# A change to a kernel

A Trainium2 kernel in raw Bass. Each change is traced through the code before it is run; then its result is given, and at the end why.

## The inputs

From the reference program:

~~~python
D_MODEL = 1024
BATCH = 1
SEQ = 256
DEPTH = 2
CTX_LEN = 256
GRID_W = 64
N_MOD = 9
D_FF = 2816
FFN_RES = 0.5
POOL_WIDTH = 256
POOL_WINDOWS = (2, 4, 8, 16)
POOL_GROUP = POOL_WIDTH // 4
DN_HEADS = 4
DN_DK = 64
DN_DV = 64
DN_CONV = 5
DN_CHUNK = 64
DN_QK = DN_HEADS * DN_DK
DN_VW = DN_HEADS * DN_DV
DN_CONV_CH = 2 * DN_QK + DN_VW
ATT_HEADS = 8
ATT_KV = 2
ATT_GROUP = ATT_HEADS // ATT_KV
ATT_HD = 64
ATT_BLOCK = 128
ROPE_BASE = 10000.0
N_BRANCH = 3
MIX_WIDTH = POOL_WIDTH + DN_VW + ATT_HEADS * ATT_HD
IN_SPLITS = (POOL_WIDTH, DN_CONV_CH, DN_VW, 4 * DN_HEADS,
             ATT_HEADS * ATT_HD, ATT_KV * ATT_HD, ATT_KV * ATT_HD, N_BRANCH * D_MODEL)
IN_COLS = POOL_WIDTH + DN_CONV_CH + DN_VW + 4 * DN_HEADS + ATT_HEADS * ATT_HD + 2 * ATT_KV * ATT_HD + N_BRANCH * D_MODEL
kernel_name = "hybrid_pool_deltanet_gqa_prefix_dit"
F32 = jnp.float32
_drawn_inputs = setup_inputs
def setup_inputs(seed: int = 0) -> dict:
    key = jax.random.key(seed)
    ks = iter(jax.random.split(key, 40))
    D = D_MODEL
    nrm = lambda shape, scale: jax.random.normal(next(ks), shape, F32) * scale
    gain = lambda shape: 1.0 + nrm(shape, 0.02)
    a_log = jnp.log(jax.random.uniform(next(ks), (DEPTH, 2, DN_HEADS), F32, 1.0, 16.0))
    dt = jnp.exp(jax.random.uniform(next(ks), (DEPTH, 2, DN_HEADS), F32, np.log(1e-3), np.log(1e-1)))
    dt_bias = dt + jnp.log(-jnp.expm1(-dt))
    w_branch = jnp.concatenate([nrm((DEPTH, POOL_WIDTH, D), POOL_WIDTH ** -0.5),
                                nrm((DEPTH, DN_VW, D), DN_VW ** -0.5),
                                nrm((DEPTH, ATT_HEADS * ATT_HD, D), (ATT_HEADS * ATT_HD) ** -0.5)], axis=1)
    return {
        "x": nrm((BATCH, SEQ, D), 1.0),
        "c": nrm((BATCH, D), 1.0),
        "ctx": nrm((BATCH, CTX_LEN, D), 1.0),
        "c_ctx": nrm((D,), 1.0),
        "w_ada": nrm((DEPTH, D, N_MOD * D), 0.5 * D ** -0.5),
        "b_ada": nrm((DEPTH, N_MOD * D), 0.02),
        "norm_ffn1": gain((DEPTH, D)),
        "w_ffn1_in": nrm((DEPTH, D, 2 * D_FF), D ** -0.5),
        "w_ffn1_out": nrm((DEPTH, D_FF, D), D_FF ** -0.5),
        "norm_mix": gain((DEPTH, D)),
        "w_in": nrm((DEPTH, D, IN_COLS), D ** -0.5),
        "pool_w": nrm((DEPTH, 4, POOL_GROUP, POOL_GROUP), POOL_GROUP ** -0.5),
        "pool_scale": gain((DEPTH, POOL_WIDTH)),
        "dn_conv": nrm((DEPTH, DN_CONV, DN_CONV_CH), DN_CONV ** -0.5),
        "dn_a_log": a_log,
        "dn_dt_bias": dt_bias,
        "dn_norm": gain((DEPTH, DN_DV)),
        "q_norm": gain((DEPTH, ATT_HD)),
        "k_norm": gain((DEPTH, ATT_HD)),
        "w_branch": w_branch,
        "w_out": nrm((DEPTH, D, D), D ** -0.5),
        "norm_ffn2": gain((DEPTH, D)),
        "w_ffn2_in": nrm((DEPTH, D, 2 * D_FF), D ** -0.5),
        "w_ffn2_out": nrm((DEPTH, D_FF, D), D_FF ** -0.5),
        "norm_final": gain((D,)),
    }
def setup_inputs(seed=0):
    import zlib
    import numpy as np
    out = dict(_drawn_inputs(seed))
    spreads = {}
    factors = {'norm_ffn1': 8.0,
     'norm_mix': 8.0,
     'pool_scale': 8.0,
     'dn_norm': 8.0,
     'q_norm': 8.0,
     'k_norm': 8.0,
     'norm_ffn2': 8.0,
     'norm_final': 2.794}
    for name, (base, spread) in spreads.items():
        noise = np.random.default_rng([zlib.crc32(name.encode()), seed]).standard_normal(out[name].shape)
        drawn = base * np.exp(spread * noise) if base else spread * noise
        out[name] = __import__('jax').numpy.asarray(drawn.astype(out[name].dtype))
    for name, factor in factors.items():
        out[name] = (out[name] * factor).astype(out[name].dtype)
    return out
~~~

## The kernel

This version passes the check below. Parts that the changes do not touch are left out, as marked.

~~~python
from contextlib import ExitStack
import numpy as np
import concourse.bass as bass
from concourse import mybir
F32 = mybir.dt.float32
F32R = mybir.dt.float32r
ACT = mybir.ActivationFunctionType
ALU = mybir.AluOpType
AXX = mybir.AxisListType.X
P = 128
D = 1024
KD = D // P
LAT, CTX = 256, 256
TOK = LAT + CTX
TT = TOK // P
DEPTH = 2
FF = 2816
KF = FF // P
# ... lines 19 to 21 left out
HD = 64
# ... lines 23 to 26 left out
ADA = N_MOD * KD
OFF_POOL, OFF_QKV, OFF_Z, OFF_BA, OFF_AQ, OFF_AK, OFF_AV, OFF_GATE = 0, 256, 1024, 1280, 1296, 1808, 1936, 2064
CHUNKS = ((0, 6), (6, 12), (12, 17), (17, 22))
N_FFN = 2 * KF + 4 * KD
N_PROJ = 16
N_MIX = N_PROJ + 4 * KD + KD
FFN_BASE = (0, N_FFN + N_MIX, 2 * N_FFN + N_MIX, 3 * N_FFN + 2 * N_MIX)
MIX_BASE = (N_FFN, 3 * N_FFN + N_MIX)
FFN_STAGE = (0, 2, 3, 5)
# ... lines 36 to 41 stand in the diff
ADA_BASE = (0, KF + KD, 2 * KF + KD + 1)
assert 2 * sum(ADA_ROUNDS) == ADA_REST
# ... lines 44 to 47 left out
N_GATE = 3 * KD
GATE_BLOCK, BRANCH_BLOCK = N_PROJ, N_PROJ + N_GATE
NORM_POINTS, DELTA_POINTS, LAST_POINTS = 9, 2 * (8 + 8), 3
def gate_plan(l):
    plan = [2 * i for i in range(NORM_POINTS)]
    plan += [2 * NORM_POINTS + (2, 4)[l] * i for i in range(NAT[l] + 1)]
    rest = N_GATE * KD - plan[-1] - 6 * LAST_POINTS
# ... lines 55 to 62 left out
C_ID, C_SWAP, C_HEADS = 0, 128, 256
# ... lines 64 to 68 left out
def build_program(nc, a):
    with ExitStack() as ctx:
        def sb(name, shape, dt=F32, at=ctx):
            return at.enter_context(nc.sbuf_tensor(name, shape, dt))
        def sem(name):
            return ctx.enter_context(nc.semaphore(name))
        class Signal:
            def __init__(self, name, *per_layer):
                self.sem = sem(name)
                self.before = [sum(per_layer[:i]) for i in range(len(per_layer))]
            def at(self, layer, n):
                return self.before[layer] + n
# ... lines 81 to 83 left out
        h_hi = sb("h_hi", [P, KD, TOK], F32R)
        h_lo = sb("h_lo", [P, KD, TOK], F32R)
        with ExitStack() as s:
            raw = sb("raw", [P, RING, KD * P], at=s)
        w_lo = sb("w_lo", [P, RING, KD * P], F32R)
        w_hi = sb("w_hi", [P, RING, KD * P], F32R)
        ada = sb("ada", [P, 2, KD * P])
        buf_a = sb("buf_a", [P, 2, TOK])
        buf_b = sb("buf_b", [P, 2, TOK])
        rms = sb("rms", [P, TOK])
        inv = sb("inv", [P, TOK])
# ... lines 95 to 100 left out
        ones = sb("ones", [P, P])
        eps_col = sb("eps_col", [P, 1])
# ... lines 103 to 110 left out
        mod = sb("mod", [P, DEPTH, ADA, 2])
        gain = sb("gain", [P, DEPTH, 3, KD, 2])
        ident = consts[:, C_ID:C_ID + P]
# ... lines 114 to 126 left out
            a_hi = sb("a_hi", [P, KF, TOK], F32R, at=s)
            a_lo = sb("a_lo", [P, KF, TOK], F32R, at=s)
# ... lines 129 to 136 left out
        v_nat = sb("v_nat", [P, TT, P], at=s)
        pool_nat = sb("pool_nat", [P, TT, 2 * P], at=s)
        pool_mats = sb("pool_mats", [P, 2, 4, LAT], at=s)
        pooled = sb("pooled", [P, 2, 2, LAT], at=s)
        prob = sb("prob", [P, 2, TOK], at=s)
        probT = sb("probT", [P, 2, TOK], at=s)
# ... lines 143 to 183 left out
        ps = ctx.enter_context(nc.psum_tensor("ps", [P, 8, 512], F32))
# ... lines 185 to 199 left out
        s_mods = sem("mods_ready")
        s_hi = sem("w_hi_ready")
        s_lo = sem("w_lo_ready")
# ... lines 203 to 208 stand in the diff
        s_mask = sem("masks_loaded")
        s_gst = [sem(f"gate_sums_stored{i}") for i in range(2)]
        s_gld = [sem(f"gate_sums_loaded{i}") for i in range(4)]
        s_x = sem("x_loaded")
        s_sum = sem("sum_ready")
        s_rt = sem("root_ready")
        s_inv = sem("inverse_root_ready")
        s_bc = sem("inverse_root_spread")
        s_t = sem("scaled_ready")
        s_hhi = sem("h_hi_ready")
        s_h = sem("h_ready")
        s_fin = sem("final_ready")
# ... lines 221 to 224 left out
        s_down = sem("down_added")
        s_act = sem("act_chain")
# ... lines 227 to 233 left out
        evac = Signal("projection_taken", N_PROJ, N_PROJ)
# ... lines 235 to 239 left out
        hin = Signal("head_inverse_roots_ready", 2, 2)
        hbc = Signal("head_roots_spread", 9 + 2, 9 + 2)
# ... lines 242 to 247 stand in the diff
        pl4 = Signal("pool_out", 2, 1)
        sco = Signal("scores_ready", *NAT)
# ... lines 250 to 301 left out
        mg = Signal("merged", KD, KD)
# ... lines 303 to 308 stand in the diff
        def halves(n):
            return [(i, slice(i * LAT, (i + 1) * LAT)) for i in range(n // LAT)]
        def tile_ready(s, k):
            if s == 0:
                return s_x, 16
# ... lines 314 to 319 stand in the diff
            return 2 * TT * i if i < 5 else 2 * TT * 5 + 2 * n_lat(l) * (i - 5)
        def n_lat(l):
# ... lines 322 to 327 stand in the diff
            return ((1, 3, 3), (4, 5, 5))[l][which]
        @block.sync
        def _(sp):
# ... lines 331 to 334 left out
            def load(j, b, src, cols=KD * P, wait=True):
                if wait:
                    sp.wait_ge(s_pe, b - RING + 1)
                sp.dma_start(raw[:, j, 0:cols], src).then_inc(s_raw[j], 16)
            def ffn(f):
                b0 = FFN_BASE[f]
                def up(it, wait=True):
                    for j in range(4):
                        load(j, b0 + 4 * it + j, a["w_up"][f, 4 * it + j], wait=wait)
# ... lines 344 to 397 left out
        def _(pool):
            pool.memset(ones[:, :], 1.0).then_inc(s_set, 1)
            pool.memset(eps_col[:, :], EPS).then_inc(s_set, 1)
            pool.memset(one_col[:, :], 1.0).then_inc(s_set, 1)
            chain = [0]
            def link(ins):
                chain[0] += 1
                ins.then_inc(s_pool, 1)
                pool.wait_ge(s_pool, chain[0])
            def square(s, n, k):
                pool.wait_ge(*tile_ready(s, k))
                xk = x[:, k, 0:n]
                if k == 0:
                    link(pool.tensor_tensor(buf_a[:, 0, 0:n], xk, xk, ALU.mult))
# ... lines 412 to 424 stand in the diff
                pool.dma_start(c_wide[:, :, :], a["c_rows"].rearrange("(o s) n -> o s n", o=1)
                               .to_broadcast([P, 2, D])).then_inc(s_wide, 16)
# ... lines 427 to 431 left out
            def mixer_pool(l):
                def gates(p):
                    for g in gates_finished(l, p):
                        n = GATE_BLOCK + g + 2
                        pool.wait_ge(s_hi, MIX_BASE[l] + n + 1)
# ... lines 437 to 509 left out
        def _(act):
            chain = [0]
            def link(ins):
                chain[0] += 1
                ins.then_inc(s_act, 1)
                act.wait_ge(s_act, chain[0])
# ... lines 516 to 529 left out
            def cast(j, cols=KD * P):
                return act.activation(w_hi[:, j % RING, 0:cols], raw[:, j, 0:cols], ACT.Copy)
            def landed(j, base, it=0):
                act.wait_ge(s_raw[j], 16 * (base // RING + 1) + 16 * it)
            def norm(s, l, which, n):
                def casts(lo, hi):
# ... lines 536 to 546 stand in the diff
                    casts(0, 2)
# ... lines 548 to 560 stand in the diff
                                              scale=gain[:, l, which, k, i:i + 1])
                    link(last)
# ... lines 563 to 568 stand in the diff
                def finish(q, j):
                    def silu():
                        act.wait_ge(s_pe, b0 + 2 * q + 1)
                        act.activation(buf_a[:, j, 0:n], ps[:, 2 * j, 0:n], ACT.Silu).then_inc(s_silu, 1)
                    def upper():
                        act.wait_ge(s_mul, p0 + q + 1)
                        act.activation(a_hi[:, q, 0:n], buf_b[:, j, 0:n], ACT.Copy).then_inc(s_ahi, 1)
                    return silu, upper
                def pair(q, j, it=0):
                    silu, upper = finish(q - 1, 1 - j)
# ... lines 579 to 584 left out
                def down(i, j):
                    k0, k1 = CHUNKS[j]
                    landed(j, b0 + 2 * KF, i)
                    cast(j, (k1 - k0) * P).then_inc(s_hi, 1)
# ... lines 589 to 593 left out
                silu, upper = finish(KF - 2, 0)
# ... lines 595 to 598 left out
                silu, upper = finish(KF - 1, 1)
# ... lines 600 to 606 left out
            def mixer_act(l):
                b0, no = MIX_BASE[l], (TOK, LAT)[l]
                act.wait_ge(s_mixw, 16 * (l + 1))
# ... lines 610 to 616 stand in the diff
                        else:
                            act.wait_ge(pads.sem, pads.at(l, 1))
                        ins = act.activation(pre[:, n % 2, :, 2:2 + LAT],
# ... lines 620 to 635 stand in the diff
                def gates(p):
                    for g in gates_finished(l, p):
                        act.wait_ge(s_pe, b0 + GATE_BLOCK + g + 1)
                        if l or g >= 2:
                            act.wait_ge(s_gst[g % 2], 16 * (N_GATE // 2 * l + g // 2))
# ... lines 641 to 650 stand in the diff
                        act.activation(qkvT[:, j, :], conv[:, j % 2, :], ACT.Silu).then_inc(qkv.sem, 1)
                    if n == N_PROJ:
                        take(N_PROJ - 1)
# ... lines 654 to 660 left out
                act.activation(g_abs[:, :, :], g_log[:, :, :], ACT.Ln, bias=one_col[:, 0:1]).then_inc(gact.sem, 1)
# ... lines 662 to 788 left out
        def _(vec):
            chain = [0]
            def link(ins):
                chain[0] += 1
                ins.then_inc(s_vec, 1)
                vec.wait_ge(s_vec, chain[0])
            def modulations(l, g0, g1):
# ... lines 796 to 811 left out
                for which in range(3):
# ... lines 813 to 818 left out
                    link(vec.scalar_tensor_tensor(
                        gain[:, l, which, :, :], mod[:, l, (3 * which + 1) * KD:(3 * which + 2) * KD, :], 1.0,
                        vecs[:, l, g:g + KD].rearrange("p (t o) -> p t o", o=1).to_broadcast([P, KD, 2]),
                        ALU.add, ALU.mult))
                vec.engine_nop().then_inc(s_mods, 1)
            def norm(s, n, final=False):
# ... lines 825 to 852 stand in the diff
                                  w_hi[:, j % RING, 0:cols].bitcast(F32), ALU.subtract).then_inc(s_lo, 1)
            def add_to_x(k, bank, n, l, which):
                for i, cols in halves(n):
                    last = vec.scalar_tensor_tensor(x[:, k, cols], ps[:, bank, cols],
                                                    mod[:, l, (3 * which + 2) * KD + k, i:i + 1], x[:, k, cols],
                                                    ALU.mult, ALU.add)
                return last
            def ffn(f):
                n, l, which = n_tok(f), f // 2, 2 * (f % 2)
                b0, p0 = FFN_BASE[f], f * KF
                def multiply(q, j):
                    vec.wait_ge(s_pe, b0 + 2 * q + 2)
# ... lines 865 to 894 left out
                def down(i, m):
                    k0, k1 = CHUNKS[m]
                    lower(m, bd + 4 * i + m, (k1 - k0) * P)
# ... lines 898 to 939 left out
                with vec.Fori(1, KD // 2) as it:
                    turn(it, 0)
# ... lines 942 to 947 stand in the diff
                b0, no = MIX_BASE[l], (TOK, LAT)[l]
# ... lines 949 to 951 left out
                vec.tensor_tensor(ba_lo[:, :], ba_raw[:, :], ba_hi[:, :].bitcast(F32),
                                  ALU.subtract).then_inc(bal.sem, 1)
                def convolve(j):
                    vec.wait_ge(evac.sem, evac.at(l, j + 1))
                    if j >= 2:
                        vec.wait_ge(qkv.sem, qkv.at(l, j - 1))
                    dst = conv[:, j % 2, :].rearrange("p (s n) -> p s n", s=2)
                    for i in range(TAPS):
# ... lines 960 to 963 left out
                        elif i < TAPS - 1:
                            link(vec.scalar_tensor_tensor(dst, src, w, dst, ALU.mult, ALU.add))
# ... lines 966 to 972 stand in the diff
                        vec.tensor_copy(ba[:, :, :], ps[:, 6, 0:TT * 16].rearrange("p (t n) -> p t n", t=TT)
# ... lines 974 to 976 left out
                        vec.tensor_tensor(gdt[:, :, :], ba[:, :, 8:16],
                                          ba_rows[:, 0:8].rearrange("p (o n) -> p o n", o=1)
                                          .to_broadcast([P, TT, 8]), ALU.add).then_inc(gab.sem, 1)
# ... lines 980 to 1174 left out
                for i in range(KD):
                    vec.wait_ge(s_pe, bm + i + 1)
# ... lines 1177 to 1180 left out
                    vec.tensor_tensor(buf_b[:, 0, 0:no], rms[:, 0:no], g[:, 2], ALU.add).then_inc(mg.sem, 1)
                    if i == 0:
                        vec.wait_ge(s_lo, bm + 2)
                    lower((i + 2) % RING, bm + i + 2)
                    vec.wait_ge(mhi.sem, mhi.at(l, i + 1))
# ... lines 1186 to 1196 stand in the diff
                    vec.wait_ge(s_first[2 + t // (KD // 2)], 16)
                for i in range(2):
# ... lines 1199 to 1217 left out
        def _(pe):
            def ada_tile(t, w):
                for k in range(KD):
                    last = pe.matmul(mod_ps[:, t, :], w[:, k * P:(k + 1) * P], c_act[:, k, :],
                                     start=(k == 0), stop=(k == KD - 1))
                last.then_inc(s_adad, 1)
# ... lines 1224 to 1228 left out
                    ada_tile(t, ada_first[:, t, :])
            def norm(s, n):
# ... lines 1231 to 1238 stand in the diff
                    ins = pe.matmul(ps[:, 6, t:t + 1], buf_b[:, 1, cols], ones[:, 0:1], start=False, stop=True)
# ... lines 1240 to 1270 stand in the diff
                    pe.wait_ge(s_h, KD * s + k + 1)
                    for m in range(2):
                        ins = products(ps[:, m, 0:n], h_hi, h_lo, m, k, k, n, k == 0, k == KD - 1)
                        if k == KD - 1:
                            ins.then_inc(s_pe, 1)
            def ffn(f):
                n, s = n_tok(f), FFN_STAGE[f]
                b0, p0 = FFN_BASE[f], f * KF
# ... lines 1279 to 1286 stand in the diff
                        up(2 * it + j, j)
                def down(it, j):
                    i = 2 * it + j
                    if not (f == 0 and isinstance(it, int)):
                        pe.wait_ge(s_down, KD * f + i - 1)
                    for m, (k0, k1) in enumerate(CHUNKS):
                        if isinstance(it, int) and i == 0:
                            pe.wait_ge(s_alo, p0 + k1)
                        pe.wait_ge(s_lo, b0 + 2 * KF + 4 * i + m + 1)
                        for k in range(k0, k1):
                            ins = products(ps[:, 4 + j, 0:n], a_hi, a_lo, m, k - k0, k, n, k == 0, k == KF - 1)
# ... lines 1298 to 1309 stand in the diff
                    for k in range(KD):
                        wh, wl = ba_hi[:, k * 16:(k + 1) * 16], ba_lo[:, k * 16:(k + 1) * 16]
                        pe.matmul(out, h_hi[:, k, cols], wh, start=(k == 0), stop=False)
# ... lines 1313 to 1323 stand in the diff
                        g, k = divmod(c, KD)
                        b = b0 + GATE_BLOCK + g
                        if k == 0:
                            pe.wait_ge(s_lo, b + 1)
# ... lines 1328 to 1332 left out
                        if k == KD - 1:
                            ins.then_inc(s_pe, 1)
# ... lines 1335 to 1356 left out
                pe.wait_ge(evac.sem, evac.at(l, N_PROJ))
# ... lines 1358 to 1361 left out
                for i in range(9):
                    spread(i, TOK if i < 5 else no, 0)
                    if i - 1 >= 4:
                        rotate(i - 1)
# ... lines 1366 to 1371 stand in the diff
                    for g in range(4):
                        r = slice((g % 2) * HD, (g % 2 + 1) * HD)
# ... lines 1374 to 1560 left out
                for i in range(KD):
                    if i >= 2:
                        pe.wait_ge(mg.sem, mg.at(l, i - 1))
                    pe.wait_ge(s_lo, bm + i + 1)
                    for k in range(KD):
                        bank, lo, hi = (0, 0, 1) if k < 2 else (1, 2, 3) if k < 4 else (2, 4, 7)
                        ins = products(ps[:, 3 * (i % 2) + bank, 0:no], a_hi, a_lo, i, k, KD + k, no, k == lo, k == hi)
# ... lines 1568 to 1577 stand in the diff
            mixer_pe(0)
            norm(2, TOK)
# ... lines 1580 to 1607 left out
    inv = (np.float32(10000.0) ** (-np.arange(n_freq, dtype=np.float32) / np.float32(n_freq))).astype(np.float32)
# ... lines 1609 to 1625 left out
    tok = np.concatenate([v["x"][0], v["ctx"].reshape(CTX, D)], 0)
# ... lines 1627 to 1638 left out
    proj, bas, gate, merge, outs, vec, pw, rows = [], [], [], [], [], [], [], []
# ... lines 1640 to 1652 left out
        cols = [chan(v["b_ada"][l][None])[:, 0], chan(v["norm_ffn1"][l][None])[:, 0],
                chan(v["norm_mix"][l][None])[:, 0], chan(v["norm_ffn2"][l][None])[:, 0],
                chan(v["pool_scale"][l][None])[:, 0],
                chan(v["dn_conv"][l]).transpose(0, 2, 1).reshape(P, 6 * TAPS)]
# ... lines 1657 to 1678 left out
~~~

## The check

Each version is built for the chip and then run in the instruction-level simulator with its race detector on. The run must end, and the outputs must be finite and agree with the reference within bounds. A version can fail by a data race, a semaphore race, a deadlock, NaN or inf, wrong values, a read of memory that it has not written, or a refusal by the build. The simulator fills memory that was never written with NaN and refuses most reads of bytes that still belong to an earlier tile.

## Change 1, to the kernel above

~~~diff
--- before.py
+++ after.py
@@ -36,6 +36,9 @@
 MIX_STAGE = (1, 4)
 STAGE_BASE = (FFN_BASE[0], MIX_BASE[0], FFN_BASE[1], FFN_BASE[2], MIX_BASE[1], FFN_BASE[3])
 RING = 4
+SPLIT_STAGES = (1, 2, 3, 4)
+NORM_PARTS = (1, 2, 2, 2, 2, 1, 1)
+SPLIT_OUT = 5
 ADA_FIRST = 2 * KD
 ADA_REST = DEPTH * ADA - ADA_FIRST
 ADA_ROUNDS = (KF + KD, KF + 1, KF // 2)
@@ -203,6 +206,8 @@
         s_pe = sem("blocks_done")
         s_acc = sem("squares_summed")
         s_sq = sem("last_square_ready")
+        s_half = sem("last_down_context_half")
+        s_addc = sem("last_down_context_added")
         s_adu = sem("ada_used")
         s_wide = sem("c_wide_loaded")
         s_wact = sem("c_wide_ready")
@@ -242,6 +247,8 @@
         hn = Signal("head_normed", 9 + 2, 9 + 2)
         swp = Signal("swapped", 5, 5)
         rop = Signal("roped", 5, 5)
+        tkt = Signal("token_rows_transposed", 3, 3)
+        tke = Signal("token_rows_ready", 3, 3)
         pl1 = Signal("pooled_sum", 2, 1)
         pl2 = Signal("pooled_taken", 2, 1)
         pl3 = Signal("pool_mixed", 2, 1)
@@ -303,6 +310,8 @@
         mhi = Signal("m_hi_ready", KD, KD)
         mlo = Signal("m_lo_ready", KD, KD)
         outd = Signal("out_added", KD, KD)
+        outh = sem("out_context_half")
+        outc = sem("out_context_added")
         block = ctx.enter_context(nc.Block())
         def n_tok(f):
             return TOK if f < 3 else LAT
@@ -314,6 +323,21 @@
             if s in (2, 5):
                 return outd.sem, outd.at(s // 3, k + 1)
             return s_down, KD * {1: 0, 3: 1, 4: 2, 6: 3}[s] + k + 1
+        def part(s, p=0):
+            return sum(NORM_PARTS[:s]) + p
+        def part_cols(s, p, n):
+            return slice(0, n) if NORM_PARTS[s] == 1 else (slice(LAT, TOK), slice(0, LAT))[p]
+        def part_tiles(s, p, n):
+            c = part_cols(s, p, n)
+            return slice(c.start // P, c.stop // P)
+        def context_ready(s):
+            if s == 2:
+                return outc, KD - SPLIT_OUT
+            return s_addc, {1: 1, 3: 2, 4: 3}[s]
+        def proj_bank(n):
+            return n if n < RING else n % 2
+        def out_bank(k, p):
+            return ((5, 0, 1), (2, 3, 4))[p][k - SPLIT_OUT]
         def root_cols(l, i):
             if i >= 9:
                 return 2 * n_lat(l) * (i - 9)
@@ -322,6 +346,8 @@
             return (TT, LAT // P)[l]
         def spread_bank(i):
             return (0, 1, 4, 5)[i % 4]
+        def channel_rows(n):
+            return (prob[:, 0, :], probT[:, 0, :], probT[:, 1, :])[n - 7]
         def scan_tile(d, t):
             return ((2, 3, 0, 1), (3, 2, 1, 0))[d][t]
         def mods_at(l, which):
@@ -412,13 +438,27 @@
                     return
                 link(pool.tensor_tensor(buf_a[:, 1, 0:n], xk, xk, ALU.mult))
                 ins = pool.tensor_tensor(buf_a[:, 0, 0:n], buf_a[:, 0, 0:n], buf_a[:, 1, 0:n], ALU.add)
-                if k < KD - 2:
+                if s == 2 or k < KD - 2:
                     link(ins)
                 else:
-                    ins.then_inc(s_acc, 1)
+                    ins.then_inc(s_acc, NORM_PARTS[s])
             def squares(s, n):
-                for k in range(KD - 1):
+                for k in range(SPLIT_OUT if s == 2 else KD - 1):
                     square(s, n, k)
+                if s == 2:
+                    for p in range(2):
+                        c = part_cols(s, p, n)
+                        for k in range(SPLIT_OUT, KD - 1):
+                            if p:
+                                pool.wait_ge(*tile_ready(s, k))
+                            else:
+                                pool.wait_ge(outc, k - SPLIT_OUT + 1)
+                            link(pool.tensor_tensor(buf_a[:, 1, c], x[:, k, c], x[:, k, c], ALU.mult))
+                            ins = pool.tensor_tensor(buf_a[:, 0, c], buf_a[:, 0, c], buf_a[:, 1, c], ALU.add)
+                            if k < KD - 2:
+                                link(ins)
+                            else:
+                                ins.then_inc(s_acc, 1)
             def load_c(f):
                 if f:
                     pool.wait_ge(*tile_ready(2, KD - 1))
@@ -536,11 +576,13 @@
                     for j in range(lo, hi):
                         landed(j, STAGE_BASE[s])
                         cast(j).then_inc(s_hi, 1)
+                if NORM_PARTS[s] == 2:
+                    return split_norm(s, l, which)
                 if 0 < s < 6:
                     casts(0, 2)
                 act.wait_ge(*tile_ready(s, KD - 1))
                 act.activation(buf_b[:, 1, 0:n], x[:, KD - 1, 0:n], ACT.Square).then_inc(s_sq, 1)
-                act.wait_ge(s_sum, s + 1)
+                act.wait_ge(s_sum, part(s) + 1)
                 act.activation(rms[:, 0:n // P], ps[:, 6, 0:n // P], ACT.Sqrt, bias=eps_col[:, 0:1],
                                scale=1.0 / D).then_inc(s_rt, 1)
                 if s == 0:
@@ -548,13 +590,13 @@
                 if which < 3:
                     act.wait_ge(s_mods, mods_at(l, which))
                 for k in range(KD):
-                    act.wait_ge(s_t, KD * s + k + 1)
+                    act.wait_ge(s_t, KD * part(s) + k + 1)
                     if which == 3:
                         act.activation(out_t[:, k, :], buf_a[:, k % 2, 0:n], ACT.Identity,
                                        scale=nfin[:, k:k + 1]).then_inc(s_fin, 1)
                         continue
                     if k >= 2:
-                        act.wait_ge(s_h, KD * s + k - 1)
+                        act.wait_ge(s_h, KD * part(s) + k - 1)
                     for i, cols in halves(n):
                         last = act.activation(buf_b[:, k % 2, cols], buf_a[:, k % 2, cols], ACT.Identity,
                                               bias=mod[:, l, 3 * which * KD + k, i:i + 1],
@@ -563,6 +605,57 @@
                     act.activation(h_hi[:, k, 0:n], buf_b[:, k % 2, 0:n], ACT.Copy).then_inc(s_hhi, 1)
                     if k == KD - 3 and s in FFN_STAGE:
                         casts(2, 4)
+            def split_norm(s, l, which):
+                shifted = [0] * KD
+                def weights(j):
+                    landed(j, STAGE_BASE[s])
+                    cast(j).then_inc(s_hi, 1)
+                def last_square(p):
+                    c = part_cols(s, p, TOK)
+                    act.wait_ge(*(tile_ready(s, KD - 1) if p else context_ready(s)))
+                    act.activation(buf_b[:, 1, c], x[:, KD - 1, c], ACT.Square).then_inc(s_sq, 1)
+                def root(p):
+                    t = part_tiles(s, p, TOK)
+                    act.wait_ge(s_sum, part(s, p) + 1)
+                    act.activation(rms[:, t], ps[:, 6 + p, t], ACT.Sqrt, bias=eps_col[:, 0:1],
+                                   scale=1.0 / D).then_inc(s_rt, 1)
+                def shift(p, k):
+                    c = part_cols(s, p, TOK)
+                    act.wait_ge(s_t, KD * part(s, p) + k + 1)
+                    if k >= 2:
+                        act.wait_ge(s_h, KD * part(s, p) + k - 1)
+                    chain[0] += 1
+                    shifted[k] = chain[0]
+                    act.activation(buf_b[:, k % 2, c], buf_a[:, k % 2, c], ACT.Identity,
+                                   bias=mod[:, l, 3 * which * KD + k, 1 - p:2 - p],
+                                   scale=gain[:, l, which, k, 1 - p:2 - p]).then_inc(s_act, 1)
+                def upper(p, k):
+                    c = part_cols(s, p, TOK)
+                    act.wait_ge(s_act, shifted[k])
+                    act.activation(h_hi[:, k, c], buf_b[:, k % 2, c], ACT.Copy).then_inc(s_hhi, 1)
+                last_square(0)
+                root(0)
+                act.wait_ge(s_mods, mods_at(l, which))
+                shift(0, 0)
+                for k in range(KD):
+                    if k + 1 < KD:
+                        shift(0, k + 1)
+                    upper(0, k)
+                    if k == 0:
+                        weights(0)
+                    if k == 2:
+                        last_square(1)
+                        weights(1)
+                    if k == 4:
+                        root(1)
+                    if k == 5:
+                        weights(2)
+                weights(3)
+                shift(1, 0)
+                for k in range(KD):
+                    if k + 1 < KD:
+                        shift(1, k + 1)
+                    upper(1, k)
             def ffn(f):
                 n = n_tok(f)
                 b0, p0 = FFN_BASE[f], f * KF
@@ -610,7 +703,7 @@
                 act.activation(ba_hi[:, :], ba_raw[:, :], ACT.Copy).then_inc(bah.sem, 1)
                 def take(n):
                     act.wait_ge(s_pe, b0 + n + 1)
-                    bank = ps[:, n % 2, :]
+                    bank = ps[:, proj_bank(n), :]
                     if n < 6:
                         if n >= 2:
                             act.wait_ge(cnv.sem, cnv.at(l, n - 1))
@@ -620,16 +713,20 @@
                                              bank.rearrange("p (s n) -> p s n", s=2), ACT.Copy)
                     elif n == 6:
                         ins = act.activation(kT[:, :], bank, ACT.Copy)
-                    elif n == 7:
-                        ins = act.activation(v_nat[:, :, :], bank.rearrange("p (t n) -> p t n", t=TT), ACT.Copy)
                     elif n < 10:
-                        ins = act.activation(pool_nat[:, 0:no // P, (n - 8) * P:(n - 7) * P],
-                                             bank[:, 0:no].rearrange("p (t n) -> p t n", n=P), ACT.Copy)
+                        tok = TOK if n == 7 else no
+                        ins = act.activation(channel_rows(n)[:, 0:tok], bank[:, 0:tok], ACT.Copy)
                     elif n < 12:
                         ins = act.activation(y[:, 2 + n - 10, 0:no], bank[:, 0:no], ACT.Silu)
                     else:
                         ins = act.activation(y[:, 4 + n - 12, 0:no], bank[:, 0:no], ACT.Copy)
                     ins.then_inc(evac.sem, 1)
+                def take_tokens(n):
+                    act.wait_ge(tkt.sem, tkt.at(l, n - 6))
+                    tok = TOK if n == 7 else no
+                    dst = v_nat[:, :, :] if n == 7 else pool_nat[:, 0:no // P, (n - 8) * P:(n - 7) * P]
+                    act.activation(dst, ps[:, n - 5, 0:tok].rearrange("p (t n) -> p t n", n=P),
+                                   ACT.Copy).then_inc(tke.sem, 1)
                 def block(n):
                     landed(n % RING, b0 + n - n % RING)
                     cast(n % RING).then_inc(s_hi, 1)
@@ -641,10 +738,12 @@
                         act.activation(ada[:, g % 2, 0:no], ps[:, 6 + g % 2, 0:no], ACT.Copy).then_inc(gev.sem, 1)
                         block(GATE_BLOCK + g + 2)
                 for n in range(N_PROJ + 2):
-                    if n >= 2:
+                    if n >= RING:
                         block(n)
                     if 1 <= n < N_PROJ:
                         take(n - 1)
+                    if 11 <= n < 14:
+                        take_tokens(n - 4)
                     if 0 <= n - 3 < 6:
                         j = n - 3
                         act.wait_ge(cnv.sem, cnv.at(l, j + 1))
@@ -825,28 +924,99 @@
                 def lowers(lo, hi):
                     for j in range(lo, hi):
                         lower(j, STAGE_BASE[s] + j)
+                if NORM_PARTS[s] == 2:
+                    return split_norm(s)
                 if 0 < s < 6:
                     lowers(0, 2)
-                vec.wait_ge(s_rt, s + 1)
+                vec.wait_ge(s_rt, part(s) + 1)
                 vec.reciprocal(inv[:, 0:n // P], rms[:, 0:n // P]).then_inc(s_inv, 1)
                 if s == 0:
                     modulations(0, 0, 2)
                     lowers(0, 2)
-                vec.wait_ge(s_bc, s + 1)
+                vec.wait_ge(s_bc, part(s) + 1)
                 def scaled(k):
                     if k >= 2:
-                        vec.wait_ge(s_fin if final else s_hhi, (0 if final else KD * s) + k - 1)
+                        vec.wait_ge(s_fin if final else s_hhi, (0 if final else KD * part(s)) + k - 1)
                     vec.tensor_tensor(buf_a[:, k % 2, 0:n], x[:, k, 0:n], ps[:, 6, 0:n], ALU.mult).then_inc(s_t, 1)
                 scaled(0)
                 for k in range(KD):
                     if k + 1 < KD:
                         scaled(k + 1)
                     if not final:
-                        vec.wait_ge(s_hhi, KD * s + k + 1)
+                        vec.wait_ge(s_hhi, KD * part(s) + k + 1)
                         vec.tensor_tensor(h_lo[:, k, 0:n], buf_b[:, k % 2, 0:n], h_hi[:, k, 0:n].bitcast(F32),
                                           ALU.subtract).then_inc(s_h, 1)
                         if k == KD - 3 and s in FFN_STAGE:
                             lowers(2, 4)
+            def split_norm(s):
+                l = s // 4
+                def add_last(p, k, bank, which):
+                    c = part_cols(s, p, TOK)
+                    return vec.scalar_tensor_tensor(x[:, k, c], ps[:, bank, c],
+                                                    mod[:, l, (3 * which + 2) * KD + k, 1 - p:2 - p],
+                                                    x[:, k, c], ALU.mult, ALU.add)
+                def add(p, k):
+                    if s == 2:
+                        if p:
+                            vec.wait_ge(s_pe, MIX_BASE[0] + BRANCH_BLOCK + KD + k + 1)
+                            add_last(p, k, out_bank(k, p), 1).then_inc(outd.sem, 1)
+                        else:
+                            vec.wait_ge(outh, k - SPLIT_OUT + 1)
+                            add_last(p, k, out_bank(k, p), 1).then_inc(outc, 1)
+                        return
+                    f = {1: 0, 3: 1, 4: 2}[s]
+                    if p:
+                        vec.wait_ge(s_pe, STAGE_BASE[s])
+                        add_last(p, k, 4, 2 * (f % 2)).then_inc(s_down, 1)
+                    else:
+                        vec.wait_ge(s_half, f + 1)
+                        add_last(p, k, 5, 2 * (f % 2)).then_inc(s_addc, 1)
+                def inverse(p):
+                    t = part_tiles(s, p, TOK)
+                    vec.wait_ge(s_rt, part(s, p) + 1)
+                    vec.reciprocal(inv[:, t], rms[:, t]).then_inc(s_inv, 1)
+                def scaled(p, k):
+                    c = part_cols(s, p, TOK)
+                    if k == 0:
+                        vec.wait_ge(s_bc, part(s, p) + 1)
+                    if k >= 2:
+                        vec.wait_ge(s_hhi, KD * part(s, p) + k - 1)
+                    vec.tensor_tensor(buf_a[:, k % 2, c], x[:, k, c], ps[:, 6 + p, c], ALU.mult).then_inc(s_t, 1)
+                def rest(p, k):
+                    c = part_cols(s, p, TOK)
+                    vec.wait_ge(s_hhi, KD * part(s, p) + k + 1)
+                    vec.tensor_tensor(h_lo[:, k, c], buf_b[:, k % 2, c], h_hi[:, k, c].bitcast(F32),
+                                      ALU.subtract).then_inc(s_h, 1)
+                if s == 2:
+                    for k in range(SPLIT_OUT, KD):
+                        add(0, k)
+                else:
+                    add(0, KD - 1)
+                inverse(0)
+                if s == 2:
+                    add(1, SPLIT_OUT)
+                scaled(0, 0)
+                for k in range(KD):
+                    if k + 1 < KD:
+                        scaled(0, k + 1)
+                    rest(0, k)
+                    if k == 0:
+                        if s == 2:
+                            add(1, SPLIT_OUT + 1)
+                        lower(0, STAGE_BASE[s])
+                    if k == 2:
+                        add(1, KD - 1)
+                        lower(1, STAGE_BASE[s] + 1)
+                    if k == 4:
+                        inverse(1)
+                    if k == 5:
+                        lower(2, STAGE_BASE[s] + 2)
+                lower(3, STAGE_BASE[s] + 3)
+                scaled(1, 0)
+                for k in range(KD):
+                    if k + 1 < KD:
+                        scaled(1, k + 1)
+                    rest(1, k)
             def lower(j, b, cols=KD * P):
                 vec.wait_ge(s_hi, b + 1)
                 vec.tensor_tensor(w_lo[:, j % RING, 0:cols], raw[:, j, 0:cols],
@@ -942,6 +1112,7 @@
                     turn(it, 1)
                 if f < 3:
                     modulations((0, 1, 1)[f], (3, 0, 3)[f], (9, 3, 9)[f])
+                    return
                 vec.wait_ge(s_pe, bd + 4 * KD)
                 add_to_x(KD - 1, 5, n, l, which).then_inc(s_down, 1)
             def mixer_vec(l):
@@ -966,7 +1137,7 @@
                         else:
                             vec.scalar_tensor_tensor(dst, src, w, dst, ALU.mult, ALU.add).then_inc(cnv.sem, 1)
                 for n in range(N_PROJ + 2):
-                    if n >= 2:
+                    if n >= RING:
                         lower(n % RING, b0 + n)
                     if n == 2:
                         vec.wait_ge(bap.sem, bap.at(l, 1))
@@ -1186,11 +1357,13 @@
                     vec.tensor_tensor(a_lo[:, i, 0:no], buf_b[:, 0, 0:no], a_hi[:, i, 0:no].bitcast(F32),
                                       ALU.subtract).then_inc(mlo.sem, 1)
                 bo = bm + KD
-                for i in range(KD):
+                for i in range(KD if l else SPLIT_OUT):
                     vec.wait_ge(s_pe, bo + i + 1)
-                    add_to_x(i, 7 * (i % 2), no, l, 1).then_inc(outd.sem, 1)
+                    add_to_x(i, 4 + i % 2, no, l, 1).then_inc(outd.sem, 1)
                     if i + 2 < KD:
                         lower((i + 2) % RING, bo + i + 2)
+                if l == 0:
+                    lower((KD - 1) % RING, bo + KD - 1)
             vec.wait_ge(s_wact, 1)
             for t in range(KD):
                 if t % (KD // 2) == 0:
@@ -1231,8 +1404,10 @@
                 if s == 0:
                     pe.wait_ge(s_set, 3)
                     pe.wait_ge(s_const, 48)
-                pe.wait_ge(s_acc, s + 1)
-                pe.wait_ge(s_sq, s + 1)
+                if NORM_PARTS[s] == 2:
+                    return
+                pe.wait_ge(s_acc, part(s) + 1)
+                pe.wait_ge(s_sq, part(s) + 1)
                 for t in range(n // P):
                     cols = slice(t * P, (t + 1) * P)
                     pe.matmul(ps[:, 6, t:t + 1], buf_a[:, 0, cols], ones[:, 0:1], start=True, stop=False)
@@ -1240,31 +1415,69 @@
                 ins.then_inc(s_sum, 1)
                 if s == 0:
                     first_modulation()
-                pe.wait_ge(s_inv, s + 1)
+                pe.wait_ge(s_inv, part(s) + 1)
                 for t in range(n // P):
                     ins = pe.matmul(ps[:, 6, t * P:(t + 1) * P], inv[:, t:t + 1].to_broadcast([P, P]), ident,
                                     start=True, stop=True)
                 ins.then_inc(s_bc, 1)
+            def part_sums(s, p):
+                t = part_tiles(s, p, TOK)
+                pe.wait_ge(s_acc, part(s, p) + 1)
+                pe.wait_ge(s_sq, part(s, p) + 1)
+                for t in range(t.start, t.stop):
+                    cols = slice(t * P, (t + 1) * P)
+                    pe.matmul(ps[:, 6 + p, t:t + 1], buf_a[:, 0, cols], ones[:, 0:1], start=True, stop=False)
+                    ins = pe.matmul(ps[:, 6 + p, t:t + 1], buf_b[:, 1, cols], ones[:, 0:1], start=False, stop=True)
+                ins.then_inc(s_sum, 1)
+            def part_spread(s, p):
+                t = part_tiles(s, p, TOK)
+                pe.wait_ge(s_inv, part(s, p) + 1)
+                for t in range(t.start, t.stop):
+                    ins = pe.matmul(ps[:, 6 + p, t * P:(t + 1) * P], inv[:, t:t + 1].to_broadcast([P, P]), ident,
+                                    start=True, stop=True)
+                ins.then_inc(s_bc, 1)
             def products(out, rows_hi, rows_lo, j, k, i, n, first, last):
                 wh, wl = w_hi[:, j % RING, k * P:(k + 1) * P], w_lo[:, j % RING, k * P:(k + 1) * P]
-                pe.matmul(out, wh, rows_hi[:, i, 0:n], start=first, stop=False)
-                pe.matmul(out, wh, rows_lo[:, i, 0:n], start=False, stop=False)
-                return pe.matmul(out, wl, rows_hi[:, i, 0:n], start=False, stop=last)
+                c = n if isinstance(n, slice) else slice(0, n)
+                pe.matmul(out, wh, rows_hi[:, i, c], start=first, stop=False)
+                pe.matmul(out, wh, rows_lo[:, i, c], start=False, stop=False)
+                return pe.matmul(out, wl, rows_hi[:, i, c], start=False, stop=last)
             def dense(j, b, bank, n, hi=h_hi, lo=h_lo, at=0):
                 pe.wait_ge(s_lo, b + 1)
                 for k in range(KD):
                     ins = products(ps[:, bank, 0:n], hi, lo, j, k, at + k, n, k == 0, k == KD - 1)
                 return ins
-            def dense_tokens(j, b, bank, n):
-                pe.wait_ge(s_lo, b + 1)
-                for t in range(n // P):
-                    out, cols = ps[:, bank, t * P:(t + 1) * P], slice(t * P, (t + 1) * P)
-                    for k in range(KD):
-                        wh, wl = w_hi[:, j % RING, k * P:(k + 1) * P], w_lo[:, j % RING, k * P:(k + 1) * P]
-                        pe.matmul(out, h_hi[:, k, cols], wh, start=(k == 0), stop=False)
-                        pe.matmul(out, h_lo[:, k, cols], wh, start=False, stop=False)
-                        ins = pe.matmul(out, h_hi[:, k, cols], wl, start=False, stop=(k == KD - 1))
-                return ins
+            def first_four(s, b):
+                lag = 2
+                for p in range(2):
+                    c = part_cols(s, p, TOK)
+                    def product(m, k):
+                        return products(ps[:, m, c], h_hi, h_lo, m, k, k, c, k == 0, k == KD - 1)
+                    pe.wait_ge(s_lo, b + 1)
+                    for k in range(KD + lag):
+                        if k < KD:
+                            pe.wait_ge(s_h, KD * part(s, p) + k + 1)
+                            ins = product(0, k)
+                        if p and k == KD - 1:
+                            ins.then_inc(s_pe, 1)
+                        if k == lag:
+                            pe.wait_ge(s_lo, b + 2)
+                        if k >= lag:
+                            ins = product(1, k - lag)
+                        if p == 0 and k == 4:
+                            part_sums(s, 1)
+                    if p:
+                        ins.then_inc(s_pe, 1)
+                    else:
+                        part_spread(s, 1)
+                    for m in range(2, RING):
+                        pe.wait_ge(s_lo, b + m + 1)
+                        if p == 0 and s == 2:
+                            pe.wait_ge(outd.sem, outd.at(0, KD - 2 + m - 2))
+                        for k in range(KD):
+                            ins = product(m, k)
+                        if p:
+                            ins.then_inc(s_pe, 1)
             def first_two(s, b, n):
                 pe.wait_ge(s_lo, b + 2)
                 for k in range(KD):
@@ -1279,8 +1492,11 @@
                 def up(q, j):
                     for m in range(2):
                         dense(2 * j + m, b0 + 2 * q + m, 2 * j + m, n).then_inc(s_pe, 1)
-                first_two(s, b0, n)
-                up(1, 1)
+                if NORM_PARTS[s] == 2:
+                    first_four(s, b0)
+                else:
+                    first_two(s, b0, n)
+                    up(1, 1)
                 with pe.Fori(1, KF // 2) as it:
                     for j in range(2):
                         pe.wait_ge(s_mul, p0 + 2 * it + j - 1)
@@ -1298,12 +1514,42 @@
                         ins.then_inc(s_pe, 1)
                 down(0, 0)
                 down(0, 1)
-                with pe.Fori(1, KD // 2) as it:
+                if f == 3:
+                    with pe.Fori(1, KD // 2) as it:
+                        down(it, 0)
+                        down(it, 1)
+                    return
+                with pe.Fori(1, KD // 2 - 1) as it:
                     down(it, 0)
                     down(it, 1)
+                i, s = KD - 1, (1, 3, 4)[f]
+                bd = b0 + 2 * KF + 4 * i
+                pe.wait_ge(s_down, KD * f + i - 2)
+                for m, (k0, k1) in enumerate(CHUNKS):
+                    pe.wait_ge(s_lo, bd - 4 + m + 1)
+                    for k in range(k0, k1):
+                        ins = products(ps[:, 4, :], a_hi, a_lo, m, k - k0, k, TOK, k == 0, k == KF - 1)
+                    ins.then_inc(s_pe, 1)
+                pe.wait_ge(s_down, KD * f + i - 1)
+                c = part_cols(s, 0, TOK)
+                for m, (k0, k1) in enumerate(CHUNKS):
+                    pe.wait_ge(s_lo, bd + m + 1)
+                    for k in range(k0, k1):
+                        ins = products(ps[:, 5, c], a_hi, a_lo, m, k - k0, k, c, k == 0, k == KF - 1)
+                ins.then_inc(s_half, 1)
+                pe.wait_ge(s_down, KD * f + i)
+                c = part_cols(s, 1, TOK)
+                for m, (k0, k1) in enumerate(CHUNKS):
+                    for k in range(k0, k1):
+                        ins = products(ps[:, 4, c], a_hi, a_lo, m, k - k0, k, c, k == 0, k == KF - 1)
+                    ins.then_inc(s_pe, 1)
+                    if m == 0:
+                        part_sums(s, 0)
+                    if m == 1:
+                        part_spread(s, 0)
             def mixer_pe(l):
                 b0, no = MIX_BASE[l], (TOK, LAT)[l]
-                first_two(MIX_STAGE[l], b0, TOK)
+                first_four(MIX_STAGE[l], b0)
                 pe.wait_ge(bal.sem, bal.at(l, 1))
                 for t in range(TT):
                     out, cols = ps[:, 6, t * 16:(t + 1) * 16], slice(t * P, (t + 1) * P)
@@ -1313,11 +1559,17 @@
                         pe.matmul(out, h_lo[:, k, cols], wh, start=False, stop=False)
                         ins = pe.matmul(out, h_hi[:, k, cols], wl, start=False, stop=(k == KD - 1))
                 ins.then_inc(bap.sem, 1)
-                for n in range(2, N_PROJ):
+                for n in range(RING, N_PROJ):
                     pe.wait_ge(evac.sem, evac.at(l, n - 1))
                     tok = TOK if n < 8 else no
-                    make = dense_tokens if 7 <= n < 10 else dense
-                    make(n, b0 + n, n % 2, tok).then_inc(s_pe, 1)
+                    dense(n, b0 + n, proj_bank(n), tok).then_inc(s_pe, 1)
+                    if 9 <= n < 12:
+                        m = n - 2
+                        pe.wait_ge(evac.sem, evac.at(l, m + 1))
+                        for t in range((TOK if m == 7 else no) // P):
+                            ins = pe.transpose(ps[:, m - 5, t * P:(t + 1) * P],
+                                               channel_rows(m)[:, t * P:(t + 1) * P], ident)
+                        ins.then_inc(tkt.sem, 1)
                 def gates(p):
                     plan = gate_plan(l)
                     for c in range(plan[p], plan[p + 1]):
@@ -1366,6 +1618,7 @@
                     gates(i)
                 rotate(8)
                 pe.wait_ge(s_pm, 32 * (l + 1))
+                pe.wait_ge(tke.sem, tke.at(l, 3))
                 for s in range(no // LAT):
                     if s:
                         pe.wait_ge(pl2.sem, pl2.at(l, s))
@@ -1568,10 +1821,28 @@
                     ins.then_inc(s_pe, 1)
                 bo = bm + KD
                 pe.wait_ge(mlo.sem, mlo.at(l, KD))
-                for i in range(KD):
+                for i in range(KD if l else SPLIT_OUT):
                     if i >= 2:
                         pe.wait_ge(outd.sem, outd.at(l, i - 1))
-                    dense(i, bo + i, 7 * (i % 2), no, a_hi, a_lo).then_inc(s_pe, 1)
+                    dense(i, bo + i, 4 + i % 2, no, a_hi, a_lo).then_inc(s_pe, 1)
+                if l:
+                    return
+                for p in range(2):
+                    c = part_cols(2, p, TOK)
+                    for i in range(SPLIT_OUT, KD):
+                        if p == 0:
+                            pe.wait_ge(s_lo, bo + i + 1)
+                            if i == SPLIT_OUT:
+                                pe.wait_ge(outd.sem, outd.at(0, SPLIT_OUT - 1))
+                        elif i == KD - 1:
+                            pe.wait_ge(outd.sem, outd.at(0, SPLIT_OUT))
+                        for k in range(KD):
+                            ins = products(ps[:, out_bank(i, p), c], a_hi, a_lo, i, k, k, c, k == 0, k == KD - 1)
+                            if p and i == SPLIT_OUT and k == KD - 3:
+                                part_sums(2, 0)
+                            if p and i == SPLIT_OUT + 1 and k == 3:
+                                part_spread(2, 0)
+                        ins.then_inc(s_pe if p else outh, 1)
             norm(0, TOK)
             ffn(0)
             norm(1, TOK)
~~~

### Trace

1. The diff, hunk by hunk.
- Constants: `NORM_PARTS = (1, 2, 2, 2, 2, 1, 1)`, `SPLIT_STAGES`, `SPLIT_OUT = 5`.
- Semaphores: `s_half`, `s_addc`, `tkt`, `tke`, `outh`, `outc`.
- Helpers: `part`, `part_cols`, `part_tiles`, `context_ready`, `proj_bank`, `out_bank`, `channel_rows`.
- GpSimd: `square` increments `s_acc` by `NORM_PARTS[s]`; stage 2 is split.
- ScalarE: `norm` counts by `part(s)`; new `split_norm`; banks and row buffers change in `take`; new `take_tokens`.
- VectorE: `norm` counts by `part(s)`; new `split_norm`; the last adds of FFN 0 to 2 and the layer 0 output move into it.
- PE: `part_sums`, `part_spread`, `first_four`; split last down tile (banks 4, 5); transposes into banks 2, 3, 4; split output product.

2. Stage numbering. `part(s)` sums to 0, 1, 3, 5, 7, 9, 10 for s = 0..6. Hence `s_h`, `s_hhi` and `s_t` advance by 8 in stage 0 and by 16 in each of stages 1 to 4. At the start of stage 5 `s_h` is 8 + 64 = 72. Every reader of these counters must use `part(s)`.

3. `s_acc`. Stage 0 gives 1. Stage 1 adds 2, giving 3, and `part_sums(1, 1)` waits for `part(1,1)+1` = 3. Stage 2 increments once per part: 4, then 5. Stages 3 and 4 give 7 and 9; stage 5 waits for 10. The counts agree. Is an increment of 2 on a compute instruction legal? The Trainium skill's overview states "compute semaphores by 1" as a constraint, yet nothing printed shows the builder refusing 2. This remains a small risk.

4. Last down tile, FFN 0. The loop `pe.Fori(1, KD // 2 - 1)` covers i = 2..5. Tile i = 6 uses bank 4 and waits for `s_down` ≥ 5, which says tile 4 was added. The context half of tile 7 goes to bank 5 after `s_down` ≥ 6 (tile 5 added). Its latent half goes to bank 4 after `s_down` ≥ 7 (tile 6 added). The four `s_pe` increments of tile 7 come with the latent half, the second use of each block, so `load`, waiting for `b - RING + 1`, cannot replace a block too early. `add(1, KD-1)` waits for `STAGE_BASE[s]`: 76 in stage 1, which is the total. This closes.

5. Could stage 1 deadlock? PE stops after m = 0 in `part_sums(1, 0)`, needing `s_sq`. ScalarE needs `s_addc` ≥ 1, VectorE gives it after `s_half` ≥ 1, which PE has already issued. The spread at m = 1 needs `inverse(0)`, with nothing else before it. At k = 2 ScalarE's `last_square(1)` follows `upper(0, 2)`, so VectorE can pass `rest(0, 2)` and make the last add. At k = 4 ScalarE waits for `part_sums(1, 1)`, PE needs `s_h` for k = 4, and VectorE gives that from `upper(0, 4)`, issued before `root(1)`. No cycle appears.

6. Shared columns of the buffers. `part_sums(s, 1)` reads `buf_a[:, 0, 0:256]` and `buf_b[:, 1, 0:256]` while part 0 scales columns 256:512; these are disjoint. `shift(1, 1)` rewrites `buf_b[:, 1, 0:256]` only after `root(1)` waited for `s_sum`. `upper` waits for `s_act` ≥ `shifted[k]`; the next shift may already be queued, but the skill states ScalarE is strict FIFO and both increments come from it, so that count includes shift k. In part 0 the scaled product reads bank 6; part 1 uses bank 7 for both sums and spread. This closes.

7. Layer 0 output. Context tiles 5, 6, 7 use banks 5, 0, 1; the first waits for `outd` ≥ 4 (tile 3, bank 5). Latent tiles use 2, 3, 4; tile 7 waits for `outd` ≥ 5 (tile 4, bank 4). `first_four` at s = 2 waits for `outd` ≥ 6 before bank 2 and ≥ 7 before bank 3, which frees latents 5 and 6. Banks 0 and 1 were read before `outc` reached 3, and every stage 2 `s_h` follows those adds on VectorE through the norm's chain. This closes.

8. Transposes. `dense` puts channels on partitions, and a transpose with `ident` restores tokens. For m = 7 the wait is `evac` ≥ 8, after `take(7)` has written `prob[:, 0, :]`. Its output bank 2 was freed by `take(2)`. m = 8, 9 likewise use banks 3, 4 after `evac` ≥ 9, 10. ScalarE takes them at n = 11, 12, 13, and PE waits for `tke` ≥ 3 before pooling. What memory `prob` shares with is in left-out lines; it is not judged.

9. `first_two`. Who still calls it? PE `ffn` calls it where `NORM_PARTS[s]` is not 2: s = 0 (f = 0) and s = 5 (`FFN_STAGE[3]`). The hunk at 1240 ends at old line 1270, inside `first_two`, on `for k in range(KD):`. The next line is printed in the kernel and no hunk changes it:
`pe.wait_ge(s_h, KD * s + k + 1)`.
At s = 0 it asks for 1..8, correct. At s = 5 it asks for 41..48. By step 2 `s_h` is already 72, while `h_lo[:, 0]` of this stage is ready only at 73. The correct values would be `KD * part(5) + k + 1` = 73..80. All eight waits pass at once.

10. Does another wait cover it? PE in `norm(5)` waits for `s_acc` ≥ 10, `s_sq` ≥ 10 and `s_inv` ≥ 10, then issues the spread into bank 6 and increments `s_bc`. `first_two` then waits for `s_lo` ≥ b + 2. `lowers(0, 2)` is issued on VectorE before `vec.wait_ge(s_rt, part(s) + 1)`, since 0 < 5 < 6, so the blocks precede the reciprocal. PE therefore starts `products(..., h_hi, h_lo, ...)` directly after the spread.

11. The writers of the same bytes: VectorE `scaled(0)` waits for `s_bc` ≥ 10, then ScalarE shifts and writes `h_hi[:, 0, 0:256]`, then VectorE writes `h_lo[:, 0, 0:256]`. None of these is ordered against the PE reads of columns 0:256. PE does not wait for `s_hhi` or `s_t` here, and the writers do not wait for these matmuls. The reads would mostly see the layer 1 mixer's `h`, so values would also be wrong, but the unordered access to `h_hi` and `h_lo` comes first.

12. Weighing. The fault in steps 9 to 11 holds on every schedule: stale counter values in `first_two` for FFN 3 leave PE reads of `h_hi`/`h_lo` unordered with the ScalarE and VectorE writes. The increment of 2 is only a possible refusal. Stages 0 to 4 trace clean in the printed lines, so the forecast is a data race in stage 5, with wrong values as its consequence.

Verdict before the run: it fails with a data race (chance of passing: 3 in 100).

### Result

The version read memory that it had not written, or went out of bounds.

~~~text
RuntimeError: Attempt to read data for sbuf tensor h_hi (id: 8) accessed memory that's potentially conflicting with
  - gate_in (line 75, 
~~~

## Trying a fix

Step 9 found it. The refused `h_hi` read fits FFN 3's `first_two` in stage 5, whose waits stop at 48; likely `gate_in` shares those bytes. The message is cut after line 75. The repair supplies 73 to 80; no other printed wait keeps the old count.

~~~diff
--- before.py
+++ after.py
@@ -1482,5 +1482,5 @@
                 pe.wait_ge(s_lo, b + 2)
                 for k in range(KD):
-                    pe.wait_ge(s_h, KD * s + k + 1)
+                    pe.wait_ge(s_h, KD * part(s) + k + 1)
                     for m in range(2):
                         ins = products(ps[:, m, 0:n], h_hi, h_lo, m, k, k, n, k == 0, k == KD - 1)
~~~

`part(0)` is 0 and `part(5)` is 9, so the waits stay 1 to 8 in stage 0 and become 73 to 80 in stage 5. VectorE reaches those values without needing these matmuls, so no cycle arises, and each `s_h` follows the writes of `h_hi` and `h_lo` for that k. The risk left is an old count in a left-out line, or a race in the transposes or split output that the refusal hid. Chance of passing: 87 in 100.

The patched version passed the check.

The run confirms that the one changed wait removes the refusal, and no second fault showed; the patched version was not run on a chip. The patch cures the fault: PE again waits for each k of stage 5's `h_hi` and `h_lo`. Stage 0 keeps its waits, and no part of the change is given up. That `gate_in` shares the bytes was a guess at left-out lines, which the run does not settle.

## Why change 1 failed

The rule is that a wait for at least a count orders a reader only if the count cannot be reached before the write it stands for. It follows from how semaphores count. Before change 1 each earlier stage added 8 to `s_h`, so `KD * s` = 40 was the right base for stage 5.

A chip would be harmed too (not run): the Trainium skill's overview of the architecture says that engines synchronise only through semaphores, so PE could multiply old bytes.

The trace in hindsight. Steps 9 and 10 reached the real cause, and their numbers recount correctly. The forecast of the kind of failure went wrong in steps 11 and 12, and the verdict carried it on as a data race. Step 11 said that "The reads would mostly see the layer 1 mixer's `h`", and step 11 also that the unordered access "comes first". Both assumed that the bytes still held `h_hi` data from stage 4, and that a race report precedes any other.

Neither was tested. The message names another tensor, `gate_in`, as potentially in conflict. The stated check also "refuses most reads of bytes that still belong to an earlier tile", and a read placed before its writer is a case that this rule can catch. That text was printed before the run and should have been weighed against the forecast of a data race.

Step 3 left an `s_acc` increment of 2 as a possible build refusal. The patched version keeps `ins.then_inc(s_acc, NORM_PARTS[s])` and passes, so this builder and simulator accept it. That says nothing about a chip.

To carry over. When a change makes some stages advance a shared counter more than before, recompute every wait on it, including those in helpers the diff leaves alone, at a stage after the change. For a read that then runs before its writer, also ask whether another tensor owned those bytes last, since the checker may report that instead of a race.
